# A change to a kernel

A Trainium2 kernel in raw Bass. Each change is traced through the code before it is run; then its result is given, and at the end why.

## The inputs

From the reference program:

~~~python
D_MODEL = 1024
BATCH = 1
SEQ = 1024
DEPTH = 2
GRID_W = 64
CTX_LEN = 256
D_MIX = 1024
HEAD_DIM = 64
EPS = 1e-6
A_GROUPS = 4
A_WIDTH = A_GROUPS * HEAD_DIM
CHUNK = 128
B_HEADS = 8
B_KV_HEADS = 2
B_GROUP = B_HEADS // B_KV_HEADS
B_WIDTH = B_HEADS * HEAD_DIM
B_KV_WIDTH = B_KV_HEADS * HEAD_DIM
Q_BLOCK = 128
ATTN_SCALE = HEAD_DIM ** -0.5
ROPE_THETA = 10000.0
HALF_ROT = HEAD_DIM // 2
ROPE_FREQS = HALF_ROT // 2
C_HEADS = 4
C_WIDTH = C_HEADS * HEAD_DIM
M_CHUNK = 128
F_BIAS_LO = 3.0
F_BIAS_HI = 6.0
SPLIT_SIZES = (A_WIDTH, A_WIDTH, A_WIDTH,
               B_WIDTH, B_KV_WIDTH, B_KV_WIDTH, B_WIDTH,
               C_WIDTH, C_WIDTH, C_WIDTH, C_WIDTH, C_WIDTH, 4 * C_HEADS)
D_IN = 3 * A_WIDTH + 2 * B_WIDTH + 2 * B_KV_WIDTH + 5 * C_WIDTH + 4 * C_HEADS
DEPTH_2 = 1
GLA_HEADS = 4
GLA_DK = 128
GLA_DV = 256
GLA_RANK = 16
GLA_TAU = 16.0
GLA_CHUNK = 64
GLA_QK = GLA_HEADS * GLA_DK
GLA_V = GLA_HEADS * GLA_DV
RET_HEADS = 4
RET_DK = 128
RET_DV = 256
def setup_inputs(seed=0):
    out = dict(first_inputs(seed))
    for name, value in second_inputs(seed + 1).items():
        if name != "x":
            out[name + "_2"] = value
    return out
def setup_inputs(seed=0):
    import zlib
    import numpy as np
    out = dict(_drawn_inputs(seed))
    spreads = {}
    factors = {'b_s': 8.0,
     'g_q': 8.0,
     'g_k': 8.0,
     'g_head': 5.52,
     'b_router_group_2': 3.547,
     'b_router_expert_2': 3.763}
    for name, (base, spread) in spreads.items():
        noise = np.random.default_rng([zlib.crc32(name.encode()), seed]).standard_normal(out[name].shape)
        drawn = base * np.exp(spread * noise) if base else spread * noise
        out[name] = __import__('jax').numpy.asarray(drawn.astype(out[name].dtype))
    for name, factor in factors.items():
        out[name] = (out[name] * factor).astype(out[name].dtype)
    return out
~~~

## The kernel

This version passes the check below. Parts that the changes do not touch are left out, as marked.

~~~python
from contextlib import ExitStack
import numpy as np
import concourse.bass as bass
from concourse import mybir
F32 = mybir.dt.float32
I32 = mybir.dt.int32
U32 = mybir.dt.uint32
ALU = mybir.AluOpType
ACT = mybir.ActivationFunctionType
AX = mybir.AxisListType.X
NC_T = 2
NL_T = 8
NT = NC_T + NL_T
T = NT * 128
# ... lines 15 to 25 left out
        self.sem, self.step, self.n, self.at, self.counted = sem, step, 0, {}, False
    def by(self, *key):
        self.n += self.step
        assert self.at.setdefault(key, self.n) == self.n, key
        return self.sem, self.step
    def of(self, *key):
        return self.sem, (self.at[key] if self.counted else self.at.get(key, 1))
# ... lines 33 to 39 left out
    def seq(self, e, ins):
        self.n += 1
        ins.then_inc(self.sem, 1)
        e.wait_ge(self.sem, self.n)
# ... lines 44 to 57 left out
def mm(e, out, pairs):
    n = len(pairs)
    for i, (l, r) in enumerate(pairs):
        ins = e.matmul(out, l, r, start=(i == 0), stop=(i == n - 1))
    return ins
def turn(e, pairs, idn):
    for o, i in pairs:
        ins = e.transpose(o, i, idn)
    return ins
def tile(t):
    return slice(t * 128, (t + 1) * 128)
def half(g):
    return slice(g * 512, (g + 1) * 512)
class Arena:
    def __init__(self, arena):
        self.arena, self.at = arena, 0
# ... lines 74 to 83 left out
def lockstep(units):
    units = list(units)
    while units:
        units = [u for u in units if next(u, units) is not units]
def staggered(units):
    before = None
    for u in units:
        for x in (u, before, u, before):
            if x is not None:
                next(x, None)
        before = u
    next(before, None)
    next(before, None)
def program(nc, I, out):
    with ExitStack() as ctx:
        arena = ctx.enter_context(nc.sbuf_tensor("arena", [128, ARENA], F32))
        psum = ctx.enter_context(nc.psum_tensor("psum", [128, 8, 512], F32))
        X1 = nc.dram_tensor("x1_scratch", [T, 1024], F32, kind="Internal").ap()
# ... lines 102 to 105 left out
        def signal(name, step=1):
# ... lines 107 to 115 left out
        P = [psum[:, i, :] for i in range(8)]
        vo, ao, go = own("vector_step"), own("scalar_step"), own("gpsimd_step")
        met = {n: signal(n + "_met") for n in ("pe", "v", "a", "g")}
        def meet(e, who, stage):
            e.drain().then_inc(*met[who].by(stage))
            for n in met:
                if n != who:
                    e.wait_ge(*met[n].of(stage))
        def all_met(e, stage):
            for n in met:
                e.wait_ge(*met[n].of(stage))
        al = Arena(arena)
        ident, ones, sel4, bsel, small = al(128), al(128), al(4, 128), al(128), al(64)
        wslot = [al(4096) for _ in range(3)]
# ... lines 130 to 135 stand in the diff
        wseq = [("ada", 0, g) for g in range(6)]
        for l in range(DEPTH):
            wseq += [("in", l, g) for g in (0, 1, 2, 3, 5)]
            wseq += [("ada", l + 1, g) for g in range(6 * (l + 1))]
            wseq += [("in", l, 4), ("in", l, 6), ("out", l, 0), ("out", l, 1)]
        wseq += [("lr",)]
        wseq += [(n, h) for h in range(4) for n in ("gla", "gg")]
        wseq += [(n, g) for g in range(2) for n in ("bg", "bgm")]
        wseq += [(n, h) for h in range(4) for n in ("ret", "rg")]
# ... lines 145 to 150 left out
        def load_w(e, name, src, cols, freed=None):
            if freed is not None:
# ... lines 153 to 156 left out
        proj, turned, prod = signal("pe_projected"), signal("pe_turned"), signal("pe_multiplied")
        acop, aexp, arst = signal("a_copied"), signal("a_exponentials"), signal("a_rstd")
        vsta, vcop, vmul = signal("v_statistics"), signal("v_copied"), signal("v_products")
        gmul = signal("g_products")
# ... lines 161 to 171 left out
        def sp_setup(e):
            for dst, src in ((ident, I["k_ident"]), (sel4[0:4], I["k_sel4"]), (bsel[0:4], I["k_bsel"]),
                             (gns[:, 0, :], I["g_norm"][0]), (gns[:, 1, :], I["g_norm"][1]),
                             (gns[:, 2, :], I["norm_mix"]), (nf, I["norm_ffn"]), (badd[0], I["b_ada"][0]),
                             (badd[1], I["b_ada"][1]), (badd[2], I["b_ada2"]), (cvec[:, 0], I["c"]),
                             (cvec[:, 1], I["c2"])):
                e.dma_start(dst, src).then_inc(*const_in.by(const_in.n))
            load_w(e, ("ada", 0, 0), I["w_ada"][0][0], 512)
            load_w(e, ("ada", 0, 1), I["w_ada"][0][1], 512)
            load_w(e, ("ada", 0, 2), I["w_ada"][0][2], 512)
        def const_ready():
# ... lines 183 to 188 stand in the diff
                vo.seq(e, e.reciprocal(ctmp, ctmp))
                e.tensor_tensor(cvec[:, i], cvec[:, i], ctmp, ALU.mult).then_inc(*vmul.by("silu", i))
        def a_setup(e):
            e.wait_ge(*const_ready())
            for i in range(2):
                if i:
                    e.wait_ge(*vmul.of("silu", 0))
# ... lines 196 to 216 stand in the diff
            e.tensor_tensor(dst[:, 4 * g:4 * g + 4, :], bank[:, 0:8].rearrange("p (j v) -> p j v", v=2),
                            bc(badd[n][:, 4 * g:4 * g + 4], 2), ALU.add).then_inc(*vmul.by("ada", n, g))
        al.at = top
# ... lines 220 to 226 stand in the diff
                return I["ctx"][tile(t), :] if t < NC_T else I["x"][tile(t - NC_T), :]
            return X1[tile(t), :]
        def sp_rows_in(e, l):
            if l:
                all_met(e, ("layer", 0))
                for t in range(NT):
                    e.wait_ge(*stored[t % 2].of(0, t))
            for t in range(NT):
                e.dma_start(Y[:, t, :], rows(l, t)).then_inc(*rows_in[t].by("in", l))
            if l == 0:
                for g in range(3, 6):
                    load_w(e, ("ada", 0, g), I["w_ada"][0][g], 512, proj.of("ada", 0, g - 3))
        def pe_ada0(e):
# ... lines 240 to 246 stand in the diff
                v_ada_row(e, 0, g, mrow0, P[(2 * g) % 8])
                v_ada_mod(e, 0, g, P[(2 * g + 1) % 8])
        def v_am(e, l):
            X, xT, scale, M, ss, sq = norm_parts(l)
            e.wait_ge(*vmul.of("ada", l, 5 if l < 2 else 11))
            vo.seq(e, e.tensor_scalar(scale, M[:, 8:16, :], 1.0, None, ALU.add))
            e.tensor_tensor(scale, scale, bc(gns[:, l, :], 2), ALU.mult).then_inc(*vmul.by("am", l))
        def norm_parts(l):
            if l < 2:
                return Y, xnT, AM, MODs[l], n_ss, n_sq
            return X_2, xnT_2, AM_2, MOD2, n_ss2, n_sq2
        def a_norm(e, l):
            X, xT, scale, bias, ss, sq = norm_parts(l)
            for t in range(NT):
                e.wait_ge(*rows_in[t].of("in", l))
                ins = e.activation(sq, X[:, t, :], ACT.Square, accum_out=ss[:, t:t + 1])
# ... lines 263 to 268 left out
            e.activation(ss, ss, ACT.Exp, scale=-0.5).then_inc(*arst.by("norm", l))
            e.wait_ge(*vmul.of("am", l))
            for t in range(NT):
                v = 1 if t < NC_T else 0
                e.wait_ge(*turned.of("norm", l, t, 0))
                for j in range(4):
                    ins = e.activation(xT[:, j, tile(t)], P[2 * (t % 4)][:, tile(j)], ACT.Identity,
                                       bias=bias[:, j, v:v + 1], scale=scale[:, j, v:v + 1])
                ins.then_inc(*acop.by("norm", l, t))
        def v_norm(e, l):
            X, xT, scale, bias, ss, sq = norm_parts(l)
# ... lines 280 to 283 left out
            for t in range(NT + 1):
# ... lines 285 to 287 left out
                if t:
                    v = 1 if t - 1 < NC_T else 0
                    e.wait_ge(*turned.of("norm", l, t - 1, 1))
                    for j in range(4, 8):
                        ins = e.tensor_scalar(xT[:, j, tile(t - 1)], P[2 * ((t - 1) % 4) + 1][:, tile(j - 4)],
                                              scale[:, j, v:v + 1], bias[:, j, v:v + 1], ALU.mult, ALU.add)
                    ins.then_inc(*vcop.by("norm", l, t - 1))
        def g_norm(e, l):
            X, xT, scale, bias, ss, sq = norm_parts(l)
            e.wait_ge(*arst.of("norm", l))
            for t in range(0, NT, 2):
                e.tensor_scalar(X[:, t, :], X[:, t, :], ss[:, t:t + 1], None, ALU.mult
                                ).then_inc(*gmul.by("norm", l, t))
        def pe_norm(e, l):
            X, xT, scale, bias, ss, sq = norm_parts(l)
            for t in range(NT):
                e.wait_ge(*(vmul if t % 2 else gmul).of("norm", l, t))
                for h in range(2):
                    if t >= 4:
                        e.wait_ge(*(vcop if h else acop).of("norm", l, t - 4))
                    turn(e, [(P[2 * (t % 4) + h][:, tile(j)], X[:, t, tile(4 * h + j)]) for j in range(4)], ident
                         ).then_inc(*turned.by("norm", l, t, h))
        al.at = keep
        KV, wsT, bsT = al(NT, 256), al(4, 128), al(4)
        vu, zb = al(4, 512), al(4, 256)
        t1a, t2a, t3a, t4a, sta = al(2, 512), al(2, 512), al(2, 256), al(2, 256), al(2, 16)
        def tiles_of(l):
            return list(range(0 if l < DEPTH - 1 else NC_T, NT))
# ... lines 316 to 324 left out
        def pe_gm(e, l):
# ... lines 326 to 329 left out
            for p in range(NT // 2 + 1):
                if p < NT // 2:
                    for t in (2 * p, 2 * p + 1):
                        full = t in tiles_of(l)
                        c0 = 0 if full else 256
                        if t > 1:
                            e.wait_ge(*(acop.of("gmz", l, t - 2) if t - 2 in tiles_of(l) else acop.of("kv", l, t - 2)))
# ... lines 337 to 353 left out
        def a_gm(e, l):
            for p in range(NT // 2 + 1):
                if p:
# ... lines 357 to 361 left out
                    for t in ts:
# ... lines 363 to 365 left out
                        e.activation(v_, v_, ACT.Exp, scale=-0.5).then_inc(*arst.by("gm", l, t))
# ... lines 367 to 371 left out
                if p < NT // 2:
                    for t in (2 * p, 2 * p + 1):
                        e.wait_ge(*proj.of("gm1", l, t))
                        e.activation(KV[:, t, :], P[t % 2][:, 256:512], ACT.Copy).then_inc(*acop.by("kv", l, t))
                        if t in tiles_of(l):
# ... lines 377 to 382 left out
                            e.activation(vu[:, t % 4, :], P[2 + t % 2], ACT.Copy).then_inc(*acop.by("gmx", l, t))
        def g_gm(e, l):
            for t in tiles_of(l):
                e.wait_ge(*aexp.of("gmz", l, t))
                e.tensor_scalar(t4a[:, t % 2, :], t4a[:, t % 2, :], 1.0, None, ALU.add).then_inc(*gmul.by("gmz", l, t))
        def v_gm_tile(e, l, t):
            x_ = vu[:, t % 4, :]
            v4 = x_[:, 0:256].rearrange("p (g d) -> p g d", g=4)
            t1, t2, t3, t4, st = t1a[:, t % 2, :], t2a[:, t % 2, :], t3a[:, t % 2, :], t4a[:, t % 2, :], sta[:, t % 2, :]
# ... lines 392 to 426 left out
            e.tensor_scalar(st[:, 4:8], st[:, 4:8], 1.0 / 64, 1e-6, ALU.mult, ALU.add).then_inc(*vsta.by("gm", l, t))
            yield
            e.wait_ge(*arst.of("gm", l, t))
            e.tensor_tensor(v4, v4, bc(st[:, 4:8], 64), ALU.mult).then_inc(*vmul.by("gmn", l, t))
            yield
            e.wait_ge(*gmul.of("gmz", l, t))
# ... lines 433 to 447 left out
            e.tensor_tensor(Y[:, t, 0:256], t3, t4, ALU.mult).then_inc(*vmul.by("gmy", l, t))
# ... lines 449 to 451 left out
        al.at = keep
        KV, kT, qT = al(NT, 256), al(2, T), al(4, T)
# ... lines 454 to 456 left out
        def sp_qk(e, l):
# ... lines 458 to 461 left out
            e.dma_start(gqk[:, 1, :], I["g_k"][l].partition_broadcast(128)).then_inc(*stage_in.by("qk", l))
            load_w(e, ("in", l, 5), I["w_in"][5][l], 512, proj.of("gm1", l, NT - 1))
        def qk_parts(t, kind):
            n = 2 if kind == "k" else 8
            x_ = KV[:, t, 0:128] if kind == "k" else qs[:, t % 4, :]
            y_, z_, st = t1b[:, t % 2, 0:64 * n], t2b[:, t % 2, 0:64 * n], stb[:, t % 2, 0:n]
# ... lines 468 to 470 left out
        def pe_qk(e, l):
            w = weight(("in", l, 2), 512)
            e.wait_ge(*w_ready(("in", l, 2)))
            def tail(t):
                yield
                e.wait_ge(*vcop.of("kdup", l, t))
                if t - 2 >= 0:
                    e.wait_ge(*acop.of("kT", l, t - 2))
# ... lines 479 to 481 left out
                if t in tiles_of(l):
                    e.wait_ge(*vmul.of("qk", l, t, "q"))
                    if t - 2 in tiles_of(l):
                        e.wait_ge(*acop.of("qT", l, t - 2))
# ... lines 486 to 496 left out
        def a_qk(e, l):
            def norm(t, kind):
                n, x_, y_, z_, st = qk_parts(t, kind)
                e.wait_ge(*vsta.of("qk", l, t, kind))
                ao.seq(e, e.activation(st, st, ACT.Ln))
                e.activation(st, st, ACT.Exp, scale=-0.5).then_inc(*arst.by("qk", l, t, kind))
            for p in range(NT // 2 + 1):
                if p:
# ... lines 505 to 507 left out
                    for t in ts:
                        e.wait_ge(*turned.of("k", l, t))
                        e.activation(kT[:, :, tile(t)], P[2 + t % 2][:, 0:256].rearrange("p (g t) -> p g t", g=2),
                                     ACT.Copy).then_inc(*acop.by("kT", l, t))
# ... lines 512 to 514 left out
                    for t in ts:
                        if t in tiles_of(l):
                            e.wait_ge(*turned.of("q", l, t))
                            e.activation(qT[:, :, tile(t)], P[4 + t % 2].rearrange("p (g t) -> p g t", g=4), ACT.Copy
                                         ).then_inc(*acop.by("qT", l, t))
                if p < NT // 2:
                    for t in (2 * p, 2 * p + 1):
                        if t in tiles_of(l):
# ... lines 523 to 525 left out
                            e.activation(qs[:, t % 4, :], P[t % 2], ACT.Copy).then_inc(*acop.by("q", l, t))
        def g_qk(e, l):
            def part(t, kind):
                n, x_, y_, z_, st = qk_parts(t, kind)
                if kind == "q":
                    e.wait_ge(*vmul.of("qk", l, t, "k"))
                    e.wait_ge(*acop.of("q", l, t))
                elif t >= 2:
                    e.wait_ge(*vmul.of("qk", l, t - 2, qk_kinds(l, t - 2)[-1]))
                e.tensor_tensor(y_, x_, x_, ALU.mult).then_inc(*gmul.by("sq", l, t, kind))
                yield
                if t >= NC_T:
# ... lines 538 to 541 left out
                    e.wait_ge(*stage_in.of("qk", l))
# ... lines 543 to 545 left out
                    ins.then_inc(*gmul.by("rot", l, t, kind))
# ... lines 547 to 550 left out
        def v_qk(e, l):
            e.wait_ge(*stage_in.of("qk", l))
            def part(t, kind):
                n, x_, y_, z_, st = qk_parts(t, kind)
                x3 = x_.rearrange("p (h d) -> p h d", h=n)
                y3 = y_.rearrange("p (h d) -> p h d", h=n)
                e.wait_ge(*gmul.of("sq", l, t, kind))
# ... lines 558 to 560 left out
                e.tensor_scalar(st, st, 1.0 / 64, 1e-6, ALU.mult, ALU.add).then_inc(*vsta.by("qk", l, t, kind))
                yield
                e.wait_ge(*arst.of("qk", l, t, kind))
# ... lines 564 to 567 left out
                if t >= NC_T:
# ... lines 569 to 574 left out
                    e.wait_ge(*gmul.of("rot", l, t, kind))
                    ins = e.tensor_tensor(x_, y_, z_, ALU.add)
                ins.then_inc(*vmul.by("qk", l, t, kind))
                yield
                if kind == "k":
                    k3 = KV[:, t, 0:128].rearrange("p (g d) -> p g d", g=2)
                    kd4 = kds[:, t % 2].rearrange("p g (r d) -> p g r d", r=2)
                    e.wait_ge(*vmul.of("qk", l, t, "k"))
# ... lines 583 to 585 left out
                    e.tensor_copy(kd4[:, :, 1, :], k3).then_inc(*vcop.by("kdup", l, t))
# ... lines 587 to 590 left out
        def pe_gate(e, l):
# ... lines 592 to 594 left out
            for t in tiles_of(l):
                for n, w in ((0, w3), (1, w5)):
                    if t - 2 in tiles_of(l):
                        e.wait_ge(*vmul.of("gate", l, t - 2, n))
                    mm(e, P[2 * n + t % 2], [(xnT[:, k, tile(t)], w[:, k, :]) for k in range(8)]
                       ).then_inc(*proj.by("gate", l, t, n))
        def a_gate(e, l):
            for t in tiles_of(l):
                for n in range(2):
                    e.wait_ge(*proj.of("gate", l, t, n))
                    if t - 1 in tiles_of(l):
                        e.wait_ge(*vmul.of("gate", l, t - 1, n))
                    e.activation((t1b if n == 0 else t2b)[:, 0, :], P[2 * n + t % 2], ACT.Exp, scale=-1.0
                                 ).then_inc(*aexp.by("gate", l, t, n))
        def v_gate(e, l):
            t1, t2 = t1b[:, 0, :], t2b[:, 0, :]
            for t in tiles_of(l):
                e.wait_ge(*aexp.of("gate", l, t, 0))
                vo.seq(e, e.tensor_scalar(t1, t1, 1.0, None, ALU.add))
                vo.seq(e, e.reciprocal(t1, t1))
                e.tensor_tensor(Y[:, t, 256:768], P[t % 2], t1, ALU.mult).then_inc(*vmul.by("gate", l, t, 0))
                e.wait_ge(*aexp.of("gate", l, t, 1))
                vo.seq(e, e.tensor_scalar(t2, t2, 1.0, None, ALU.add))
                vo.seq(e, e.tensor_tensor(t2[:, 0:256], t2[:, 0:256], t2[:, 256:512], ALU.mult))
                vo.seq(e, e.reciprocal(t2[:, 0:256], t2[:, 0:256]))
# ... lines 620 to 636 stand in the diff
            for g in range(ng):
                load_w(e, ("ada", l + 1, g), ada_src(l + 1, g), 512,
                       freed[g] if g < 3 else proj.of("ada", l + 1, g - 3))
# ... lines 640 to 751 stand in the diff
        gb4 = gates_b[0:4, 0:4]
        def sp_ml(e, l):
            all_met(e, ("att", l))
            e.dma_start(gb4, I["b_gates"][l]).then_inc(*stage_in.by("b_gates", l))
            load_w(e, ("out", l, 1), I["w_out"][l][1], 512, proj.of("ml4", l, NT - 1))
        def pe_ml(e, l):
            w4, w6 = weight(("in", l, 4), 512), weight(("in", l, 6), 272)
            e.wait_ge(*w_ready(("in", l, 4)))
            e.wait_ge(*w_ready(("in", l, 6)))
            for t in range(NT):
                i = t % 2
                if t >= 2:
                    e.wait_ge(*vcop.of("mlv", l, t - 2))
                mm(e, P[i], [(xnT[:, k, tile(t)], w4[:, k, :]) for k in range(8)]).then_inc(*proj.by("ml4", l, t))
                if t >= 2:
                    e.wait_ge(*acop.of("mlg", l, t - 2))
                mm(e, P[2 + i][:, 0:272], [(xnT[:, k, tile(t)], w6[:, k, :]) for k in range(8)]
                   ).then_inc(*proj.by("ml6", l, t))
                e.wait_ge(*acop.of("mlg", l, t))
                if t >= 2:
                    e.wait_ge(*vcop.of("mlqk", l, t - 2))
                turn(e, [(P[4 + i][:, tile(j)], graw[:, i, tile(j)]) for j in range(2)] +
                     [(P[4 + i][:, tile(2 + j)], kc[:, t, tile(j)]) for j in range(2)], ident
# ... lines 775 to 777 left out
                turn(e, [(P[6 + i][0:4, tile(j)], graw[:, i, 256 + 4 * j:260 + 4 * j]) for j in range(4)], ident
                     ).then_inc(*turned.by("mlif", l, t))
        def a_ml(e, l):
            for t in range(NT):
                i = t % 2
                e.wait_ge(*proj.of("ml4", l, t))
                e.activation(kc[:, t, :], P[i][:, 0:256], ACT.Copy, scale=0.125).then_inc(*acop.by("mlk", l, t))
# ... lines 785 to 787 left out
                e.activation(graw[:, i, 0:272], P[2 + i][:, 0:272], ACT.Copy).then_inc(*acop.by("mlg", l, t))
                e.wait_ge(*turned.of("mlif", l, t))
                e.activation(LIF[0:4, :, tile(t)], P[6 + i][0:4, :].rearrange("p (g t) -> p g t", g=4), ACT.Copy
                             ).then_inc(*acop.by("mlif", l, t))
        def v_ml(e, l):
            e.memset(va[:, :, :, 64:65], 1.0)
            for t in range(NT):
                i = t % 2
                e.wait_ge(*acop.of("mlk", l, t))
                e.tensor_copy(va[:, t, :, 0:64], P[i][:, 256:512].rearrange("p (h d) -> p h d", h=4)
                              ).then_inc(*vcop.by("mlv", l, t))
                e.wait_ge(*turned.of("mlqk", l, t))
                e.tensor_copy(qkT[:, :, tile(t)], P[4 + i].rearrange("p (g t) -> p g t", g=4)
                              ).then_inc(*vcop.by("mlqk", l, t))
        al.at = top
        B_, M_, Wd, NM, stack, rst = (al(T) for _ in range(6))
        HF = al(NT, 256)
        assert al.at <= top + 8 * T
        al.at = keep + NT * 256 + NT * 260 + 4 * T + 2 * 288 + 4 * T
# ... lines 807 to 814 left out
        def sp_gates(e, l):
# ... lines 816 to 818 left out
            e.dma_start(rst[0:4, :], I["k_rst"][0:4, :]).then_inc(*stage_in.by("gates", l))
# ... lines 820 to 822 left out
        def v_gates(e, l):
            e.wait_ge(*stage_in.of("gates", l))
# ... lines 825 to 834 left out
        def a_gates(e, l):
            for j in (2, 3):
# ... lines 837 to 840 left out
                e.activation(y_, y_, ACT.Ln, bias=1.0).then_inc(*aexp.by("soft", l, j))
# ... lines 842 to 845 left out
        def v_scan_gates(e, l, d):
# ... lines 847 to 874 left out
            e.tensor_tensor(dx, bc(ends, 4), mid(ident[0:4, 0:4], NT), ALU.mult).then_inc(*vsta.by("ends", l, d))
# ... lines 876 to 887 left out
        def a_scan_gates(e, l, d):
# ... lines 889 to 891 left out
            for c0 in range(0, NT, 4):
                n = min(4, NT - c0)
                e.wait_ge(*turned.of("cols", l, d, c0))
                e.activation(colq[:, c0:c0 + n, :], P[1 + c0 // 4][:, 0:n * 128].rearrange("p (c t) -> p c t", c=n),
                             ACT.Exp).then_inc(*aexp.by("cols", l, d, c0))
        def chunk_banks(n_):
            return P[0], (P[1], P[2]), (P[3], P[4]), P[5], P[6 + n_ % 2]
        def pe_chunk(e, l, d, n_, c):
# ... lines 900 to 941 left out
            if yield_state:
                kw3 = kw[:, i, :].rearrange("p (h n) -> p h n", h=4)
                e.wait_ge(*gmul.of("kw", l, d, c))
# ... lines 945 to 950 left out
        def v_chunk(e, l, d, n_, c):
# ... lines 952 to 960 left out
            if full:
# ... lines 962 to 968 left out
                e.wait_ge(*stage_in.of("gates", l))
# ... lines 970 to 1054 left out
        al.at = top
        yT = al(8, T)
        al.at = keep
# ... lines 1058 to 1171 left out
        al.at = top
# ... lines 1173 to 1176 left out
        al.at = work
# ... lines 1178 to 1190 left out
        al.at = work
# ... lines 1192 to 1257 left out
        def a_gla_in(e, h):
            e.wait_ge(*stage_in.of("wlr", h))
            for d, b_ in ((0, bf), (1, bb)):
                for n, (a0, a1) in enumerate(COLS3):
                    e.wait_ge(*proj.of("z", h, d, n))
                    e.activation(b_[:, a0:a1], P[3 * d + n][:, 0:a1 - a0], ACT.Identity,
                                 bias=bz[:, 4 * d + h:4 * d + h + 1]).then_inc(*acop.by("z", h, d, n))
# ... lines 1265 to 1297 left out
        def gla_sums(d):
            b_ = bb if d else bf
# ... lines 1300 to 1565 left out
        al.at = ret_work
# ... lines 1567 to 1612 left out
        al.at = ret_work
# ... lines 1614 to 1854 left out
        al.at = ret_work
# ... lines 1856 to 1937 left out
        def a_hn(e):
            for t in range(NL_T):
                e.wait_ge(*turned.of("hn", t, 0))
                for j in range(4):
                    ins = e.activation(OT[:, j, tile(t)], P[2 * (t % 4)][:, tile(j)], ACT.Identity,
                                       bias=MOD2[:, 24 + j, 0:1], scale=AF[:, j:j + 1])
# ... lines 1944 to 1952 left out
        al.at = ret_work
# ... lines 1954 to 2153 left out
        def a_turn(e, n):
# ... lines 2155 to 2157 left out
            for j in range(4):
                ins = e.activation(xb[n % 2][:, j, :], P[0][:, tile(j)], ACT.Identity, bias=MOD2[:, 24 + j, 0:1],
                                   scale=AF[:, j:j + 1])
            ins.then_inc(*acop.by("x", n))
        def a_experts(e):
            a_turn(e, 0)
            for n in range(NB + 1):
# ... lines 2165 to 2171 left out
                if n:
# ... lines 2173 to 2181 left out
                    e.activation(yo[m % 3][:, half(0)], P[5], ACT.Copy).then_inc(*acop.by("down", m))
        def v_turn(e, n):
# ... lines 2184 to 2189 left out
            ins.then_inc(*vcop.by("x", n))
        def v_experts(e):
            v_turn(e, 0)
            for n in range(NB + 1):
# ... lines 2194 to 2204 left out
                if n:
# ... lines 2206 to 2209 left out
                    e.tensor_copy(yo[m % 3][:, half(1)], P[6]).then_inc(*vcop.by("down", m))
# ... lines 2211 to 2230 left out
        al.at = ret_work
# ... lines 2232 to 2242 left out
        def a_final(e):
            a_row(e, ("gate_row3",), gtr3, 8, P[0:4])
            for t in range(NL_T):
                e.wait_ge(*gmul.of("final", t))
# ... lines 2247 to 2252 left out
            e.activation(ss3, ss3, ACT.Exp, scale=-0.5).then_inc(*arst.by("final"))
        def g_final(e):
            for t in range(NL_T):
                e.wait_ge(*vmul.of("final_g", t))
                e.tensor_tensor(Yc[:, t, :], Yc[:, t, :], XO[:, t, :], ALU.add).then_inc(*gmul.by("final", t))
# ... lines 2258 to 2359 left out
        def scalar(e):
            e.preload_act_table_set("natural_log_exp_and_others")
            a_setup(e)
            for l in range(DEPTH):
# ... lines 2364 to 2368 left out
                meet(e, "a", ("qk", l))
                a_gate(e, l)
                meet(e, "a", ("gate", l))
                a_att(e, l)
                meet(e, "a", ("att", l))
                a_ml(e, l)
                meet(e, "a", ("ml", l))
                a_gates(e, l)
                meet(e, "a", ("gates", l))
# ... lines 2378 to 2393 left out
            a_out2(e)
            meet(e, "a", ("out2",))
            a_hn(e)
            meet(e, "a", ("hn",))
            a_route(e)
            meet(e, "a", ("routed",))
            a_experts(e)
            meet(e, "a", ("experts",))
# ... lines 2402 to 2414 stand in the diff
                    meet(e, "g", ("scan", l, d))
                meet(e, "g", ("layer", l))
            g_norm(e, 2)
            meet(e, "g", ("norm", 2))
            g_gla(e)
            meet(e, "g", ("gla",))
            g_merge(e, "bg")
            meet(e, "g", ("merged", "bg"))
# ... lines 2423 to 2524 left out
    row, col = (tok // 64).astype(np.float32), (tok % 64).astype(np.float32)
# ... lines 2526 to 2625 left out
~~~

## The check

Each version is built for the chip and then run in the instruction-level simulator with its race detector on. The run must end, and the outputs must be finite and agree with the reference within bounds. A version can fail by a data race, a semaphore race, a deadlock, NaN or inf, wrong values, a read of memory that it has not written, or a refusal by the build. The simulator fills memory that was never written with NaN and refuses most reads of bytes that still belong to an earlier tile. The race detector takes semaphore waits and drains, with what follows from them, as order. Queue order serves between TensorE's matmuls and transposes, except in the row-tile case below; on another engine it does not order a compute instruction's write after an earlier compute instruction's read, whatever the distance. It also counts as data races, when nothing orders them, two engines on one PSUM bank and 32-partition quadrant, reads included; two matmuls from different row tiles of one tiling mode into one bank and quadrant; and two Pool instructions in which different Q7 cores both read or both write the same 16 partitions, the cores being counted from each operand's start partition. A wait on an engine's compute instruction covers its earlier compute instructions. Most reads of SBUF or PSUM bytes last written under another tensor's name are refused, padding included.

## Change 1, to the kernel above

~~~diff
--- before.py
+++ after.py
@@ -130,6 +130,7 @@
         w_in_ = [landed(f"weights_landed{i}") for i in range(3)]
         MODs, MOD2 = [al(24, 2), al(24, 2)], al(48, 2)
         cvec, ctmp = al(2, 8, 2), al(8, 2)
+        fold = al(2)
         badd = [al(24), al(24), al(48)]
         gns, nf = al(3, 8), al(8)
         top = al.at
@@ -183,6 +184,8 @@
             return const_in.sem, 16 * 12
         def v_setup(e):
             e.memset(ones, 1.0).then_inc(*vmul.by("ones"))
+            e.wait_ge(*aexp.of("silu", 0))
+            e.tensor_reduce(fold, ident.rearrange("p (j x) -> p x j", j=4)[:, 0:2, :], AX, ALU.add)
             for i in range(2):
                 e.wait_ge(*aexp.of("silu", i))
                 vo.seq(e, e.tensor_scalar(ctmp, ctmp, 1.0, None, ALU.add))
@@ -196,21 +199,29 @@
                 e.activation(ctmp, cvec[:, i], ACT.Exp, scale=-1.0).then_inc(*aexp.by("silu", i))
         def ada_src(n, g):
             return I["w_ada"][n][g] if n < 2 else I["w_ada2"][g]
-        def pe_ada(e, n, g, bank):
+        def g_pad(e, n, pad):
+            go.seq(e, e.memset(pad, 0.0))
+            e.wait_ge(*vmul.of("silu", 0 if n < 2 else 1))
+            e.tensor_copy(pad[:, :, 0:2], cvec[:, 0 if n < 2 else 1]).then_inc(*gmul.by("pad", n))
+        def pe_ada(e, n, g, pad, bank):
             w = weight(("ada", n, g), 512)
             e.wait_ge(*w_ready(("ada", n, g)))
-            e.wait_ge(*vmul.of("silu", 0 if n < 2 else 1))
-            mm(e, bank[0:2, :], [(cvec[:, 0 if n < 2 else 1, k, :], w[:, k, :]) for k in range(8)]
-               ).then_inc(*proj.by("ada", n, g))
+            e.wait_ge(*gmul.of("pad", n))
+            for s in range(2):
+                for j in range(4):
+                    ins = e.matmul(bank[32 * j:32 * j + 32, :], pad[:, 2 * j + s, :], w[:, 2 * j + s, :],
+                                   start=(s == 0), stop=(s == 1))
+            ins.then_inc(*proj.by("ada", n, g))
         def v_ada_row(e, n, g, mrow, bank):
             e.wait_ge(*proj.of("ada", n, g))
             if g:
                 e.wait_ge(*turned.of("ada", n, g - 1))
-            e.tensor_copy(mrow[0:2, :], bank[0:2, :]).then_inc(*vcop.by("ada", n, g))
+            e.tensor_copy(mrow, bank.rearrange("p (j c) -> p j c", j=4)).then_inc(*vcop.by("ada", n, g))
         def pe_ada_turn(e, n, g, mrow, bank):
             e.wait_ge(*vcop.of("ada", n, g))
-            turn(e, [(bank[:, 2 * j:2 * j + 2], mrow[0:2, 128 * j:128 * j + 128]) for j in range(4)],
-                 ident[0:2, 0:2]).then_inc(*turned.by("ada", n, g))
+            for j in range(4):
+                ins = e.matmul(bank[:, 2 * j:2 * j + 2], mrow[:, j, :], fold, start=True, stop=True)
+            ins.then_inc(*turned.by("ada", n, g))
         def v_ada_mod(e, n, g, bank):
             dst = (MODs[0], MODs[1], MOD2)[n]
             e.wait_ge(*turned.of("ada", n, g))
@@ -220,7 +231,7 @@
         xnT, Y = al(8, T), al(NT, 1024)
         AM, gates_b = al(8, 2), al(16)
         keep = al.at
-        mrow0 = al(512)
+        mrow0, pad0 = al(4, 128), al(8, 32)
         n_ss, n_sq = al(NT), al(1024)
         def rows(l, t):
             if l == 0:
@@ -240,7 +251,7 @@
             e.wait_ge(*const_ready())
             e.wait_ge(*vmul.of("ones"))
             for g in range(6):
-                pe_ada(e, 0, g, P[(2 * g) % 8])
+                pe_ada(e, 0, g, pad0, P[(2 * g) % 8])
                 pe_ada_turn(e, 0, g, mrow0, P[(2 * g + 1) % 8])
         def v_ada0(e):
             for g in range(6):
@@ -620,17 +631,19 @@
                 e.tensor_tensor(Y[:, t, 768:1024], P[2 + t % 2][:, 256:512], t2[:, 0:256], ALU.mult
                                 ).then_inc(*vmul.by("gate", l, t, 1))
         al.at = mark
-        Pm, PT, sts = al(2, T), al(2, T), al(4, 4)
-        mrow1 = al(512)
-        sets = [psum[:, 0:3, :].rearrange("p b n -> p (b n)"), psum[:, 3:6, :].rearrange("p b n -> p (b n)")]
+        Pm, PT, sts = al(2, 2 * T), al(2 * T), al(4, 8)
+        Of, pad1 = al(2, 128), al(8, 32)
+        mrow1 = KV[:, 0:4, 0:128]
+        S5 = psum[:, 0:5, :].rearrange("p b n -> p (b n)")
         def att_units(l):
-            return [(t, h) for t in tiles_of(l) for h in range(8)]
+            return [(t, h) for t in tiles_of(l) for h in range(0, 8, 2)]
+        def att_tiles(l, u):
+            return NC_T if att_units(l)[u][0] < NC_T else NT
         def ada_steps(l, u):
-            ng, step = (6, 10) if l == 0 else (12, 5)
-            load = u // step if u >= 3 and u % step == 3 and u // step < ng else None
-            mul = u // step - 1 if u > step and u % step == 1 and u // step - 1 < ng else None
-            tr = u // step - 1 if u >= 3 + step and u % step == 3 and u // step - 1 < ng else None
-            return load, mul, tr
+            ng, step = (6, 6) if l == 0 else (12, 2)
+            mul = (u - 2) // step if u >= 2 and (u - 2) % step == 0 and (u - 2) // step < ng else None
+            tr = (u - 3) // step if u >= 3 and (u - 3) % step == 0 and (u - 3) // step < ng else None
+            return mul, tr
         def sp_att(e, l):
             freed = [proj.of("q", l, NT - 1), proj.of("gate", l, NT - 1, 0), proj.of("gate", l, NT - 1, 1)]
             ng = 6 if l == 0 else 12
@@ -640,112 +653,137 @@
             load_w(e, ("in", l, 4), I["w_in"][4][l], 512, proj.of("ada", l + 1, ng - 3))
             load_w(e, ("in", l, 6), I["w_in"][6][l], 272, proj.of("ada", l + 1, ng - 2))
             load_w(e, ("out", l, 0), I["w_out"][l][0], 512, proj.of("ada", l + 1, ng - 1))
+        def copied_P(l, u, g):
+            return (acop if g < 3 else vcop).of("PT", l, u, g)
+        def att_scores(l, u, r):
+            if att_tiles(l, u) == NT:
+                return S5[:, r * T:(r + 1) * T]
+            return P[3 * r][:, 0:NC_T * 128]
+        def score_parts(l, u):
+            if att_tiles(l, u) < NT:
+                return [(0, 0, 256), (1, 0, 256)]
+            return [(0, 1024, 1280), (1, 256, 768), (0, 0, 512), (1, 768, 1280), (0, 512, 1024), (1, 0, 256)]
         def pe_att(e, l):
             units = att_units(l)
-            def bank_free(u):
-                load, mul, tr = ada_steps(l, u + 1)
-                if tr is not None:
-                    return vmul.of("ada", l + 1, tr)
-                if mul is not None:
-                    return vcop.of("ada", l + 1, mul)
-                return vmul.of("att", l, u - 2) if u >= 2 else None
+            bank_free = [None, None]
+            def take(i):
+                if bank_free[i]:
+                    e.wait_ge(*bank_free[i])
+            def turn_P(u, g):
+                take(g % 2)
+                n = att_tiles(l, u) * 128
+                turn(e, [(P[5 + g % 2][:, tile(2 * j + r)], Pm[:, u % 2, r * n + (2 * g + j) * 128:r * n + (2 * g + j + 1) * 128])
+                         for j in range(2) for r in range(2)], ident).then_inc(*turned.by("P", l, u, g))
+                bank_free[g % 2] = copied_P(l, u, g)
+            def turn_values(u):
+                e.wait_ge(*acop.of("values", l, u))
+                take(1)
+                turn(e, [(P[6][:, 0:128], Of[:, u % 2, :])], ident).then_inc(*turned.by("values", l, u))
+                bank_free[1] = vmul.of("att", l, u)
             for u in range(len(units) + 2):
                 if u < len(units):
                     t, h = units[u]
-                    n = (NC_T if t < NC_T else NT) * 128
-                    base = 64 * (h % 2)
-                    if u >= 2:
-                        e.wait_ge(*vcop.of("PT", l, u - 2))
-                        if units[u - 2][0] >= NC_T:
-                            e.wait_ge(*acop.of("PT", l, u - 2))
-                    for c in range(0, n, 512):
-                        w_ = min(512, n - c)
-                        ins = e.matmul(sets[u % 2][:, c:c + w_], qT[base:base + 64, h // 2, tile(t)],
-                                       kT[base:base + 64, h // 4, c:c + w_], start=True, stop=True)
-                    ins.then_inc(*prod.by("scores", l, u))
+                    n = att_tiles(l, u) * 128
+                    if u:
+                        e.wait_ge(*aexp.of("att", l, u - 1, 1))
+                    for r, a_, b_ in score_parts(l, u):
+                        if (r, a_, n) == (1, 0, T):
+                            e.wait_ge(*prod.of("scores", l, u, 0, T))
+                        ins = e.matmul(att_scores(l, u, r)[:, a_:b_], qT[64 * r:64 * r + 64, h // 2, tile(t)],
+                                       kT[64 * r:64 * r + 64, h // 4, a_:b_], start=True, stop=True)
+                        if (r, b_) in ((0, T), (0, n - 256), (1, 256)) or n < T:
+                            ins.then_inc(*prod.by("scores", l, u, r, b_))
                 if 0 < u <= len(units):
-                    t, h = units[u - 1]
-                    nt = NC_T if t < NC_T else NT
-                    e.wait_ge(*aexp.of("att", l, u - 1))
-                    for c in range(0, nt, 4):
-                        turn(e, [(sets[(u - 1) % 2][:, tile(c + j)], Pm[:, (u - 1) % 2, tile(c + j)])
-                                 for j in range(min(4, nt - c))], ident).then_inc(*turned.by("P", l, u - 1, c))
-                if u > 1:
-                    t, h = units[u - 2]
-                    nt = NC_T if t < NC_T else NT
-                    g = h // 4
-                    e.wait_ge(*vcop.of("PT", l, u - 2))
-                    if t >= NC_T:
-                        e.wait_ge(*acop.of("PT", l, u - 2))
-                    free = bank_free(u - 2)
-                    if free:
-                        e.wait_ge(*free)
-                    mm(e, psum[:, 6 + u % 2, 0:64], [(PT[:, u % 2, tile(c)], KV[:, c, 128 + 64 * g:192 + 64 * g])
-                                                     for c in range(nt)]).then_inc(*prod.by("values", l, u - 2))
-                load, mul, tr = ada_steps(l, u)
-                bank = psum[:, 6 + (u + 1) % 2, :]
-                if mul is not None or tr is not None:
-                    e.wait_ge(*vmul.of("att", l, u - 3))
+                    v = u - 1
+                    t, h = units[v]
+                    ng = att_tiles(l, v) // 2
+                    e.wait_ge(*aexp.of("att", l, v, 1))
+                    for g in range(min(2, ng)):
+                        turn_P(v, g)
+                    for g in range(ng):
+                        e.wait_ge(*copied_P(l, v, g))
+                        if g + 2 < ng:
+                            turn_P(v, g + 2)
+                        if g == max(0, ng - 2) and v:
+                            turn_values(v - 1)
+                        if g == 0 and v:
+                            e.wait_ge(*acop.of("values", l, v - 1))
+                        for j in range(2):
+                            for r in range(2):
+                                ins = e.matmul(P[7][64 * r:64 * r + 64, 0:128],
+                                               KV[:, 2 * g + j, 128 + 64 * (h // 4):192 + 64 * (h // 4)],
+                                               PT[:, tile(4 * g + 2 * j + r)], start=(g == 0 and j == 0),
+                                               stop=(g == ng - 1 and j == 1))
+                    ins.then_inc(*prod.by("values", l, v))
+                if u == len(units) + 1:
+                    turn_values(u - 2)
+                mul, tr = ada_steps(l, u)
                 if mul is not None:
-                    pe_ada(e, l + 1, mul, bank)
+                    take(0)
+                    pe_ada(e, l + 1, mul, pad1, P[5])
+                    bank_free[0] = vcop.of("ada", l + 1, mul)
                 if tr is not None:
-                    pe_ada_turn(e, l + 1, tr, mrow1, bank)
+                    take(1)
+                    pe_ada_turn(e, l + 1, tr, mrow1, P[6])
+                    bank_free[1] = vmul.of("ada", l + 1, tr)
         def v_att(e, l):
             units = att_units(l)
             for u in range(len(units) + 2):
                 if u < len(units):
-                    t, h = units[u]
-                    n = (NC_T if t < NC_T else NT) * 128
-                    mx = sts[:, u % 4, 0:1]
-                    e.wait_ge(*prod.of("scores", l, u))
-                    vo.seq(e, e.tensor_reduce(mx, sets[u % 2][:, 0:n], AX, ALU.max))
-                    e.tensor_scalar(mx, mx, -0.125, None, ALU.mult).then_inc(*vsta.by("att", l, u))
+                    st = sts[:, u % 4, :]
+                    e.wait_ge(*prod.of("scores", l, u, 0, 1024 if att_tiles(l, u) == NT else 256))
+                    e.wait_ge(*prod.of("scores", l, u, 1, 256))
+                    if att_tiles(l, u) == NT:
+                        vo.seq(e, e.tensor_reduce(st[:, 0:2], P[2].rearrange("p (r n) -> p r n", r=2), AX, ALU.max))
+                        for r in range(2):
+                            vo.seq(e, e.tensor_reduce(st[:, 2 + r:3 + r], S5[:, 1536 * r:1536 * r + 1024], AX, ALU.max))
+                            e.tensor_scalar(st[:, 2 + r:3 + r], st[:, 2 + r:3 + r], st[:, r:r + 1], -0.125, ALU.max, ALU.mult
+                                            ).then_inc(*vsta.by("att", l, u, r))
+                    else:
+                        for r in range(2):
+                            vo.seq(e, e.tensor_reduce(st[:, 2 + r:3 + r], att_scores(l, u, r), AX, ALU.max))
+                            e.tensor_scalar(st[:, 2 + r:3 + r], st[:, 2 + r:3 + r], -0.125, None, ALU.mult
+                                            ).then_inc(*vsta.by("att", l, u, r))
                 if 0 < u <= len(units):
-                    t, h = units[u - 1]
-                    n = 128 * min(4, NC_T if t < NC_T else NT)
-                    i = (u - 1) % 2
-                    e.wait_ge(*turned.of("P", l, u - 1, 0))
-                    if u >= 3:
-                        e.wait_ge(*prod.of("values", l, u - 3))
-                    e.tensor_copy(PT[:, i, 0:n], sets[i][:, 0:n]).then_inc(*vcop.by("PT", l, u - 1))
+                    for g in range(3, att_tiles(l, u - 1) // 2):
+                        e.wait_ge(*turned.of("P", l, u - 1, g))
+                        e.tensor_copy(PT[:, half(g)], P[5 + g % 2]).then_inc(*vcop.by("PT", l, u - 1, g))
                 if u > 1:
                     t, h = units[u - 2]
-                    rs = sts[:, (u - 2) % 4, 2:3]
-                    yv = Y[:, t, 256 + 64 * h:320 + 64 * h]
-                    e.wait_ge(*aexp.of("att", l, u - 2))
-                    vo.seq(e, e.reciprocal(rs, sts[:, (u - 2) % 4, 1:2]))
-                    e.wait_ge(*prod.of("values", l, u - 2))
-                    e.scalar_tensor_tensor(yv, psum[:, 6 + u % 2, 0:64], rs, yv, ALU.mult, ALU.mult
-                                           ).then_inc(*vmul.by("att", l, u - 2))
-                load, mul, tr = ada_steps(l, u)
-                bank = psum[:, 6 + (u + 1) % 2, :]
+                    st = sts[:, (u - 2) % 4, :]
+                    e.wait_ge(*aexp.of("att", l, u - 2, 1))
+                    vo.seq(e, e.reciprocal(st[:, 6:8], st[:, 4:6]))
+                    e.wait_ge(*turned.of("values", l, u - 2))
+                    for r in range(2):
+                        yv = Y[:, t, 256 + 64 * (h + r):320 + 64 * (h + r)]
+                        ins = e.scalar_tensor_tensor(yv, P[6][:, 64 * r:64 * r + 64], st[:, 6 + r:7 + r], yv, ALU.mult, ALU.mult)
+                    ins.then_inc(*vmul.by("att", l, u - 2))
+                mul, tr = ada_steps(l, u)
                 if mul is not None:
-                    v_ada_row(e, l + 1, mul, mrow1, bank)
+                    v_ada_row(e, l + 1, mul, mrow1, P[5])
                 if tr is not None:
-                    v_ada_mod(e, l + 1, tr, bank)
+                    v_ada_mod(e, l + 1, tr, P[6])
         def a_att(e, l):
             units = att_units(l)
             for u in range(len(units) + 1):
-                if 0 < u:
-                    t, h = units[u - 1]
-                    i = (u - 1) % 2
-                    if t >= NC_T:
-                        if u >= 3:
-                            e.wait_ge(*prod.of("values", l, u - 3))
-                        for c in (4, 8):
-                            n = min(4, NT - c)
-                            e.wait_ge(*turned.of("P", l, u - 1, c))
-                            ins = e.activation(PT[:, i, c * 128:(c + n) * 128], sets[i][:, c * 128:(c + n) * 128], ACT.Copy)
-                        ins.then_inc(*acop.by("PT", l, u - 1))
+                if u:
+                    for g in range(min(3, att_tiles(l, u - 1) // 2)):
+                        e.wait_ge(*turned.of("P", l, u - 1, g))
+                        e.activation(PT[:, half(g)], P[5 + g % 2], ACT.Copy).then_inc(*acop.by("PT", l, u - 1, g))
                 if u < len(units):
-                    t, h = units[u]
-                    n = (NC_T if t < NC_T else NT) * 128
-                    mx = sts[:, u % 4, 0:1]
-                    e.wait_ge(*vsta.of("att", l, u))
-                    if u >= 2:
-                        e.wait_ge(*turned.of("P", l, u - 2, 0 if units[u - 2][0] < NC_T else 8))
-                    e.activation(Pm[:, u % 2, 0:n], sets[u % 2][:, 0:n], ACT.Exp, bias=mx, scale=0.125,
-                                 accum_out=sts[:, u % 4, 1:2]).then_inc(*aexp.by("att", l, u))
+                    n, st = att_tiles(l, u) * 128, sts[:, u % 4, :]
+                    if u > 1:
+                        e.wait_ge(*turned.of("P", l, u - 2, att_tiles(l, u - 2) // 2 - 1))
+                    for r in range(2):
+                        e.wait_ge(*vsta.of("att", l, u, r))
+                        e.activation(Pm[:, u % 2, r * n:(r + 1) * n], att_scores(l, u, r), ACT.Exp, bias=st[:, 2 + r:3 + r],
+                                     scale=0.125, accum_out=st[:, 4 + r:5 + r]).then_inc(*aexp.by("att", l, u, r))
+                if u:
+                    v = u - 1
+                    e.wait_ge(*prod.of("values", l, v))
+                    if v > 1:
+                        e.wait_ge(*turned.of("values", l, v - 2))
+                    e.activation(Of[:, v % 2, :], P[7][:, 0:128], ACT.Copy).then_inc(*acop.by("values", l, v))
         al.at = keep
         kc, va, qkT = al(NT, 256), al(NT, 4, 65), al(4, T)
         graw, LIF = al(2, 288), al(4, T)
@@ -2402,13 +2440,17 @@
             meet(e, "a", ("combined",))
             a_final(e)
         def gpsimd(e):
+            g_pad(e, 0, pad0)
             for l in range(DEPTH):
                 g_norm(e, l)
                 meet(e, "g", ("norm", l))
                 g_gm(e, l)
                 meet(e, "g", ("gm", l))
                 g_qk(e, l)
-                for stage in ("qk", "gate", "att", "ml", "gates"):
+                meet(e, "g", ("qk", l))
+                meet(e, "g", ("gate", l))
+                g_pad(e, l + 1, pad1)
+                for stage in ("att", "ml", "gates"):
                     meet(e, "g", (stage, l))
                 for d in range(2):
                     staggered(g_chunk(e, l, d, n, c) for n, c in enumerate(scan_order(d)))
~~~

### Trace

1. Hunks in order.
- `fold = al(2)` adds 2 words before `top`.
- `v_setup` waits `aexp` silu 0 and reduces `ident` into `fold`.
- `g_pad` on Pool builds `pad` from `cvec`. `pe_ada` uses four 32-column tiles; `mrow` grows to 128 partitions; `pe_ada_turn` becomes a matmul against `fold`.
- `mrow0, pad0` sit at `keep`, and `pe_ada0` passes `pad0`.
- Attention buffers: `Pm` al(2,2T), `PT` al(2T), `sts` al(4,8), `Of`, `pad1`, and `mrow1` inside `KV`. PSUM: `S5` is banks 0-4, turns use 5 and 6, values use 7. `ada_steps` loses `load`.
- `pe_att`, `v_att`, `a_att` handle two heads per unit.
- The Pool program gains two `g_pad` calls.

2. `fold`. `ident.rearrange("p (j x) -> p x j", j=4)[:, 0:2, :]` is [128,2,4]; its X sum is 1 where p%32 == x. Is `ident` landed? Vector waits for silu 0, whose activation follows `e.wait_ge(*const_ready())` on ScalarE. That activation for i=0 needs nothing from Vector, so no cycle forms. PE reads `fold` after `vcop.of("ada", n, g)`, a later Vector instruction that covers the reduce.

3. `g_pad`. `go.seq` separates the memset from the copy. The copy has [128,8,2] on both sides and waits `vmul` silu. Index 0 serves n=0 and 1; index 1 serves n=2. In layer l it runs with n=l+1 after the Pool's `meet` on gate, so the t1b/t2b bytes that `pad1` may cover are idle. `e.wait_ge(*gmul.of("pad", n))` closes PE's read.

4. `pe_ada`. For s=0 then 1, j=0..3: output partitions 32j..32j+31, lhsT [128,32], rhs [128,512], one full bank. Could one start clear another group? The Trainium skill's PSUM page says first_mm clears only the bank's written quadrants; each j has its own quadrant. Row 32j+v holds k=2j and 2j+1; rows 32j+2 to 32j+31 are zeros. All 128 rows are written before `v_ada_row` copies them, so no NaN enters. The turn computes sum over p of mrow[p,j,m]*fold[p,v], which adds the four partial rows. It has the old [128,2] placement.

5. `mrow1 = KV[:, 0:4, 0:128]`. Are those bytes live? Attention reads only `KV[:, c, 128:256]`; the key half was turned into `kT` before the qk meet. The rewrite for g waits `turned` g-1.

6. Space. Words up to `top`: 960 + 12288 + 96 + 96 + 48 + 2 + 96 + 32 = 13618. `xnT` and `Y` add 20480, `AM` and `gates_b` 32: `keep` = 34130. If `mark` follows `qT`, it is keep+10240. The new buffers are 5120+2560+32+256+256 = 8224, ending at word 52594, or 210376 bytes. The SBUF page's figure is about 208 KiB, some 212,800 bytes, so about 2,400 remain. `ARENA`'s value and the line setting `mark` are left out; this stays a residual risk.

7. Scores, main unit. In order: r0 1024-1280 in bank 2 low; r1 256-768 at S5 1536-2048, bank 3; r0 0-512 bank 0; r1 768-1280 bank 4; r0 512-1024 bank 1; r1 0-256 at S5 1280-1536, bank 2 high. Two row tiles meet only in bank 2. Does anything separate them? `e.wait_ge(*prod.of("scores", l, u, 0, T))` stands before the last one, and the first one increments that key. Increments are (0,1280), (0,1024), (1,256), the very keys Vector and PE ask for. Context units use banks 0 and 3, both keys (r,256) counted. The next unit's writes wait `aexp` (u-1,1).

8. Vector statistics against ScalarE. Vector reads bank 2 first, then banks 0-1, increments vsta r=0, then reads 3-4. ScalarE's r=0 exp reads banks 0, 1, 2 meanwhile: disjoint. Its r=1 exp reads banks 2-4 after vsta r=1. The maxima: st[0] is r0's last 256, st[1] is r1's first 256, combined by max and then times -0.125. Each chained step has `vo.seq`. Reuse of `sts` four units on: `scores` u+4 follows ScalarE's exp of u+3, and Vector has waited on itself since its old reads.

9. Turns, unit v with ng=5. g=0 bank 5, g=1 bank 6, g=2 bank 5 after copied 0, g=3 bank 6 after copied 1, g=4 bank 5 after copied 2. At g=3, after copied 3, `turn_values(v-1)` takes bank 6. The next unit's g=1 takes bank 6 behind `vmul` att(v-1). `take` thus holds every writer behind the last reader. ScalarE copies g<3 and Vector 3 and 4, in banks kept apart by these waits. With ng=1 only bank 5 is turned and values again use 6.

10. `PT` has a single buffer. Can a copy of unit v overwrite data that values v-1 reads? The copy waits `turned` P(v,g); values v-1 were issued on PE before that turn, so the wait covers them. The index tile(4g+2j+r) matches half(g) plus tile(2j+r); 5*512 = 2560 fits. `Pm` is rewritten only after the last turn of u-2.

11. Values. r=0 writes partitions 0-63 and r=1 64-127 of bank 7. Interleaved start flags touch different quadrants. K is 128 for both, so these are column tiles rather than row tiles. Reuse waits `acop` values(v-1); `Of[v%2]` waits `turned` values(v-2). Turned, columns 64r.. belong to head h+r, matching `yv` and st[6+r].

12. Deadlock. First trip u=0: scores, statistics, exp. u=1: PE scores 1, turns of 0; ScalarE copies g<3 before exp 1; Vector does statistics 1, which need only PE, then copies 3 and 4. Middle trip u: PE needs values copy v-1, done by ScalarE at trip u-1 after exp u-1. `turn_values(u-2)` precedes Vector's att(u-2), and PE's remaining wait is copied 4, which Vector does earlier in that trip. The last trip len+1 turns values len-1, with ScalarE's copy done at trip len.

13. Ada steps. Layer 0: mul at u=2,8,..,32, tr one trip later, within 42 trips. Layer 1: mul 2..24, tr 3..25, within 34. Vector's row copy waits PE at the end of the same trip; PE's next use of bank 5 waits that vcop. `sp_att` frees by `proj` ada g-3, still counted on each group's last matmul. No load waits on a later step.

14. Weighing. No race, cycle or wrong index appears on printed lines. The riskiest new access is the pair of row tiles in bank 2, closed by the wait on `prod` (0,T). What remains open is the hidden `ARENA` size. The forecast is that the version passes.

Verdict before the run: it passes the check (chance of passing: 82 in 100).

### Result

The version passed the check. It also gave the right result on a Trainium2 chip.

## Why change 1 passed

A near version failed with a data race:

~~~text
PsumBankConflict: PSUM bank conflict (core 0): PE WRITE(psum) and the earlier PE WRITE(psum) both use PSUM bank 2, partitions 0-31, and nothing orders them: the earlier instruction is PE instruction #743 and engine PE is only synchronized with PE instructions through #737. PSUM collision: two Tensor Engine matmuls from different row tiles (stationary operands at SBUF partitions 0 and 64, tiling mode 64x128) write the same PSUM bank quadrant (partitions 0-127 and 0-127) without ordering. The PE array runs different row tiles of one tiling mode concurrently; on trn2 this is NRT error 1004 (PSUM_COLLISION) at 4 or more fp32 columns per matmul and silently wrong sums at 1-2 columns.
[cut]
~~~

From that version to this one:

~~~diff
--- before.py
+++ after.py
@@ -684,12 +684,14 @@
                 if u < len(units):
                     t, h = units[u]
+                    n = att_tiles(l, u) * 128
                     if u:
                         e.wait_ge(*aexp.of("att", l, u - 1, 1))
                     for r, a_, b_ in score_parts(l, u):
+                        if (r, a_, n) == (1, 0, T):
+                            e.wait_ge(*prod.of("scores", l, u, 0, T))
                         ins = e.matmul(att_scores(l, u, r)[:, a_:b_], qT[64 * r:64 * r + 64, h // 2, tile(t)],
                                        kT[64 * r:64 * r + 64, h // 4, a_:b_], start=True, stop=True)
-                        if r == 0 and b_ in (256, 1024):
-                            ins.then_inc(*prod.by("scores", l, u, 0))
-                    ins.then_inc(*prod.by("scores", l, u, 1))
+                        if (r, b_) in ((0, T), (0, n - 256), (1, 256)) or n < T:
+                            ins.then_inc(*prod.by("scores", l, u, r, b_))
                 if 0 < u <= len(units):
                     v = u - 1
@@ -730,6 +732,6 @@
                 if u < len(units):
                     st = sts[:, u % 4, :]
-                    e.wait_ge(*prod.of("scores", l, u, 0))
-                    e.wait_ge(*prod.of("scores", l, u, 1))
+                    e.wait_ge(*prod.of("scores", l, u, 0, 1024 if att_tiles(l, u) == NT else 256))
+                    e.wait_ge(*prod.of("scores", l, u, 1, 256))
                     if att_tiles(l, u) == NT:
                         vo.seq(e, e.tensor_reduce(st[:, 0:2], P[2].rearrange("p (r n) -> p r n", r=2), AX, ALU.max))
~~~

The weakest place is PSUM bank 2. In a main unit, head r=0 takes `S5` columns 0 to 1279 and head r=1 takes 1280 to 2559, so both write bank 2 (1024 to 1535): parts `(0, 1024, 1280)` and `(1, 0, 256)`. Their operands start at SBUF partitions 0 and 64 with K=64, which makes them different row tiles, and each fills all 128 output partitions.

The deciding rule, in the Trainium skill's PSUM page and in the message, is that matmuls from different row tiles of one tiling mode may run concurrently and must not write one bank and quadrant unordered. `score_parts` puts these two first and last, with four matmuls between them, but distance is no order. The line that keeps it right is `e.wait_ge(*prod.of("scores", l, u, 0, T))`, fed by the increment on the `(0, T)` part.

The near version lacked that wait and had no increment on that part. Its message names bank 2, starts 0 and 64, and synchronization only through #737, short of #743. The pair is these two parts: they are the only different row tiles sharing a bank within a main unit, and the repair, whose one new order is the wait between them, passed. Across units, `aexp.of("att", l, u - 1, 1)` separates the writes. The chip run gave the right result.

The trace in hindsight. Step 7 decided it: it found that two row tiles share only bank 2 and named the `prod` wait and the matmul that increments it. The recount agrees: keys (0,1280), (0,1024) and (1,256) for a main unit; 42 and 34 trips; 8224 new words ending at word 52594 under the step's assumption. Step 6 rested on the left-out `ARENA` and the unseen line setting `mark`, and step 3 on where `pad1` falls. The pass settles that the build found room and that the detector saw no conflict there, without giving the addresses.

To carry over. When two heads' score matmuls start at SBUF partitions 0 and 64 and their outputs are packed across PSUM banks, list each part's bank; any bank and quadrant shared by both row tiles in one tiling mode needs a wait or an explicit drain between the two matmuls, however many others are issued between them.
